# A change to a kernel

A Trainium2 kernel in raw Bass. Each change is traced through the code before it is run; then its result is given, and at the end why.

## The inputs

From the reference program:

~~~python
D_MODEL = 2048
BATCH = 1
SEQ = 256
DEPTH = 2
DEC_BATCH = 8
DEC_SEQ = 16
PAST_LEN = 512
CHUNK = 64
N_MIXERS = 2
N_SB_LAYERS = (DEPTH + 1) // 2
N_POOL_LAYERS = DEPTH // 2
N_HEADS = 16
HEAD_DIM = D_MODEL // N_HEADS
Q_BLOCK = 128
POOL_WINDOWS = (2, 4, 8, 16)
N_POOL_GROUPS = len(POOL_WINDOWS)
POOL_GROUP = D_MODEL // N_POOL_GROUPS
POOL_STATE = max(POOL_WINDOWS) - 1
D_FF = -(-8 * D_MODEL // (3 * 256)) * 256
N_MOD = 6
EPS = 1e-6
kernel_name = 'stickbreak_pool_streaming_encoder_step'
_drawn_inputs = setup_inputs
def setup_inputs(seed: int = 0) -> dict:
    key = jax.random.key(seed)
    ks = jax.random.split(key, 24)
    f32 = jnp.float32
    nrm = lambda k, shape, s: jax.random.normal(k, shape, f32) * s
    return {
        'x_prompt': nrm(ks[0], (BATCH, SEQ, D_MODEL), 1.0),
        'x_sample': nrm(ks[1], (DEC_BATCH, DEC_SEQ, D_MODEL), 1.0),
        'c_prompt': nrm(ks[2], (BATCH, D_MODEL), 1.0),
        'c_sample': nrm(ks[3], (DEC_BATCH, D_MODEL), 1.0),
        'cache_k': nrm(ks[4], (N_SB_LAYERS, DEC_BATCH, PAST_LEN, N_HEADS, HEAD_DIM), 1.0),
        'cache_v': nrm(ks[5], (N_SB_LAYERS, DEC_BATCH, PAST_LEN, N_HEADS, HEAD_DIM), 1.0),
        'state_pool': nrm(ks[6], (N_POOL_LAYERS, DEC_BATCH, POOL_STATE, D_MODEL), 1.0),
        'w_ada': nrm(ks[7], (DEPTH, D_MODEL, N_MOD * D_MODEL), 0.5 * D_MODEL ** -0.5),
        'b_ada': nrm(ks[8], (DEPTH, N_MOD * D_MODEL), 0.01),
        'g_mix': 1.0 + nrm(ks[9], (DEPTH, D_MODEL), 0.01),
        'g_ffn': 1.0 + nrm(ks[10], (DEPTH, D_MODEL), 0.01),
        'w_qkv': nrm(ks[11], (N_SB_LAYERS, D_MODEL, 3 * D_MODEL), D_MODEL ** -0.5),
        'g_q': 1.0 + nrm(ks[12], (N_SB_LAYERS, HEAD_DIM), 0.01),
        'g_k': 1.0 + nrm(ks[13], (N_SB_LAYERS, HEAD_DIM), 0.01),
        'w_o': nrm(ks[14], (N_SB_LAYERS, D_MODEL, D_MODEL), D_MODEL ** -0.5),
        'w_pool': nrm(ks[15], (N_POOL_LAYERS, N_POOL_GROUPS, POOL_GROUP, POOL_GROUP), POOL_GROUP ** -0.5),
        'pool_scale': 1.0 + nrm(ks[16], (N_POOL_LAYERS, D_MODEL), 0.1),
        'w_gate': nrm(ks[17], (DEPTH, D_MODEL, D_FF), D_MODEL ** -0.5),
        'w_up': nrm(ks[18], (DEPTH, D_MODEL, D_FF), D_MODEL ** -0.5),
        'w_down': nrm(ks[19], (DEPTH, D_FF, D_MODEL), D_FF ** -0.5),
    }
def setup_inputs(seed=0):
    import zlib
    import numpy as np
    out = dict(_drawn_inputs(seed))
    spreads = {}
    factors = {'b_ada': 3.338, 'g_mix': 5.613, 'g_ffn': 8.0, 'g_q': 8.0, 'g_k': 5.506}
    for name, (base, spread) in spreads.items():
        noise = np.random.default_rng([zlib.crc32(name.encode()), seed]).standard_normal(out[name].shape)
        drawn = base * np.exp(spread * noise) if base else spread * noise
        out[name] = __import__('jax').numpy.asarray(drawn.astype(out[name].dtype))
    for name, factor in factors.items():
        out[name] = (out[name] * factor).astype(out[name].dtype)
    return out
~~~

## The kernel

This version passes the check below. Parts that the changes do not touch are left out, as marked.

~~~python
from contextlib import ExitStack, contextmanager
import numpy as np
import concourse.bass as bass
from concourse import mybir
f32 = mybir.dt.float32
f32r = mybir.dt.float32r
bf16 = mybir.dt.bfloat16
ACT = mybir.ActivationFunctionType
ALU = mybir.AluOpType
AX = mybir.AxisListType
ds = bass.ds
P = 128
D = 2048
KT = D // P
NH, HD = 16, 128
PROMPT, STREAMS, STEP = 256, 8, 16
SAMPLE = STREAMS * STEP
TOK = PROMPT + SAMPLE
# ... lines 19 to 21 left out
FF = 5632
CHUNKS = FF // 512
NC = 1 + STREAMS
NMOD = 6
MODT = NMOD * D // P
# ... lines 27 to 33 left out
W_O = 2 * (3 * HG - EARLY)
W_FFN0 = W_O + 8
W_POOL = W_FFN0 + 5 * CHUNKS
W_FFN1 = W_POOL + 1
FIRST = (0, 4, 1, 5, 2, 6, 3, 7)
ADA_QKV = len(FIRST)
ADA_O = ADA_QKV + 3 * HG - EARLY
ADA_FFN = ADA_O + 4
ADA_POOL = ADA_FFN + 2 * CHUNKS
ADA_END = NMOD * 2 * D // 512
R_O, R_FFN0, R_POOL = 0, 4, 4 + 4 * CHUNKS
R_FFN1 = R_POOL + 4
# ... lines 46 to 49 left out
class Tally:
    def __init__(self, sem):
        self.sem, self.base, self.n, self.i = sem, 0, 0, None
    def mark(self, instruction):
        instruction.then_inc(self.sem, 1)
        self.n += 1
# ... lines 56 to 69 left out
def encoder_step(nc, x_prompt, x_sample, c_prompt, c_sample, cache_k, cache_v, state_pool,
# ... lines 71 to 75 left out
    with ctx:
        sem_of = {}
        def sem(name):
            sem_of[name] = ctx.enter_context(nc.semaphore(name))
            return sem_of[name]
# ... lines 81 to 83 left out
        def at(offset, name, shape, dt=f32):
            return nc.alloc_sbuf_tensor_at(name, shape, dt, offset=arena_start + offset)
# ... lines 86 to 91 left out
        h_hi, H0 = nxt("h_hi", [P, KT, TOK], f32r)
        h_lo, _ = nxt("h_lo", [P, KT, TOK], f32r)
# ... lines 94 to 96 left out
        act_f, R2 = nxt("act_f", [P, 4, TOK])
        act_hi, _ = nxt("act_hi", [P, 4, TOK], f32r)
        act_lo, _ = nxt("act_lo", [P, 4, TOK], f32r)
        modT, _ = nxt("modT", [P, 2, MODT, NC])
        par, _ = nxt("par", [P, 2 * MODT + 5 * KT])
        coef, _ = nxt("coef", [P, KT, NC])
# ... lines 103 to 105 left out
        ones, _ = nxt("ones", [P, P])
# ... lines 107 to 113 left out
        rsb, _ = nxt("rsb", [P, TOK])
# ... lines 115 to 122 left out
        w_mid = at(R1 + 32768, "w_mid", [P, 4, 4, 512])
        c_rest = at(H0 + 42496, "c_rest", [P, KT, NC])
        xrow = at(H0, "xrow", [P, TT, D])
        crow = at(H0 + 24576, "crow", [NC, D])
        csil = at(H0 + 32768, "csil", [NC, D])
# ... lines 128 to 134 stand in the diff
        sum_a = at(R2 + 4160, "sum_a", [P, 2, EXT])
        sum_b = at(R2 + 8320, "sum_b", [P, 2, EXT])
        urow = at(R2 + 12480, "urow", [P, 2, 256])
        hrow = at(R2 + 14528, "hrow", [STREAMS * STATE, 2, 256])
        u_dense = at(R2 + 16576, "u_dense", [P, 2, SAMPLE])
# ... lines 140 to 152 left out
        bank = ctx.enter_context(nc.psum_tensor("bank", [P, 8, 512], f32))
        early_loaded = [sem(f"early_loaded{s}") for s in range(EARLY)]
        early_hi, early_lo, early_used = sem("early_hi"), sem("early_lo"), sem("early_used")
        ada_loaded, ada_used = [sem(f"ada_loaded{s}") for s in range(4)], sem("ada_used")
# ... lines 157 to 159 left out
        hi_ready, lo_ready, sub_used = sem("hi_ready"), sem("lo_ready"), sem("sub_used")
# ... lines 161 to 164 left out
        cT_done, c_ready, parT_done, par_ready = sem("cT_done"), sem("c_ready"), sem("parT_done"), sem("par_ready")
        top_rest = sem("top_rest")
# ... lines 167 to 173 stand in the diff
        qk_taken, qk_ready, v_taken = sem("qk_taken"), sem("qk_ready"), sem("v_taken")
        stored = [sem("stored_qv"), sem("stored_k")]
# ... lines 176 to 187 left out
        residual_taken = sem("residual_taken")
# ... lines 189 to 197 left out
        def quads(t, k0, n=4):
            v = t[:, k0:k0 + n, :]
            return v[:, :, 0:PROMPT], v[:, :, PROMPT:TOK].rearrange("p k (b t) -> p k b t", b=STREAMS)
        def per_stream(m, n=4):
            return m[:, :, 1:NC].unsqueeze(3).to_broadcast([P, n, STREAMS, STEP])
# ... lines 203 to 213 left out
        def norm_plan(n):
            layer, ffn = n // 2, n % 2
# ... lines 216 to 220 left out
        def other_half(i):
# ... lines 222 to 231 stand in the diff
            def load(W, s, src):
                sp.wait_ge(lo_ready, 4 * W + s - 3)
                sp.dma_start(raw[:, s], src).then_inc(raw_loaded[s], 16)
            def load_first(i, j):
                if i:
                    sp.wait_ge(ada_used, 4 * i + j - 3)
# ... lines 238 to 366 left out
        def _(pool):
            step = Tally(pool_step)
# ... lines 369 to 418 left out
        def _(act):
            step = Tally(act_step)
# ... lines 421 to 425 left out
            def hi(W, subs):
                for s in subs:
                    act.wait_ge(raw_loaded[s], 16 * W + 16)
                    free(W, s)
                    act.activation(w_hi[:, s], raw[:, s], ACT.Copy).then_inc(hi_ready, 1)
            def top(W, subs):
                for s in subs:
                    act.wait_ge(raw_loaded[s], 16 * W + 16)
                    free(W, s)
                    act.activation(w_top[:, s, 0], raw[:, s], ACT.Copy).then_inc(hi_ready, 1)
            def mixed(W, n):
                W, s = unit(W, n)
                if n % 2:
                    top(W, [s])
                else:
                    hi(W, [s])
            def dense(W, n):
                W, s = unit(W, n)
                hi(W, [s])
            def mod_out(used, a, acc_bank, done=sub_used):
                act.wait_ge(done, used)
                if not isinstance(a, int) or a:
                    act.wait_ge(ada_t, a)
                act.activation(mod[:], bank[:, acc_bank, :], ACT.Copy).then_inc(mod_ready, 1)
            def early(d):
                s = d % EARLY
                act.wait_ge(early_loaded[s], 16 * (d // EARLY + 1))
# ... lines 453 to 484 stand in the diff
                src = x_prompt[0, t * P:(t + 1) * P] if t < 2 else x_sample.rearrange("b t n -> (b t) n")
# ... lines 486 to 488 left out
            for i, g in enumerate((g_mix, g_ffn)):
                for l in range(2):
                    r = KT * (2 * i + l)
                    act.dma_start(prow[r:r + KT, 2], g[l].rearrange("(a n) -> a n", n=P)).then_inc(par_loaded, 16)
            act.dma_start(prow[4 * KT:5 * KT, 2], pool_scale[0].rearrange("(a n) -> a n", n=P)).then_inc(par_loaded, 16)
            for i, g in enumerate((g_q, g_k)):
                act.dma_start(gqk[:, i], g[0:1, :].to_broadcast([P, HD])).then_inc(gqk_loaded, 16)
# ... lines 496 to 498 left out
            for t in range(TT):
                if t >= 2:
                    act.wait_ge(row_summed, t - 1)
                act.activation(row_sq[:, t % 2], xrow[:, t], ACT.Square).then_inc(row_squared, 1)
            mod_out(4, 0, 6, ada_used)
            for i in range(1, 12, 2):
                t, q = i // 4, i % 4
                act.wait_ge(xT_done, i + 1)
                act.activation(x[:, 4 * q:4 * q + 4, t * P:(t + 1) * P],
                               bank[:, i % 6].rearrange("p (k c) -> p k c", k=4), ACT.Copy).then_inc(xT_act, 1)
# ... lines 509 to 520 stand in the diff
                else:
                    act.wait_ge(sub_used, 8 * (n - EARLY) + 7)
            def square_heads(n):
# ... lines 524 to 527 left out
                act.activation(sq[:], bank[:, qkv_half(n):qkv_half(n) + 3, :], ACT.Square).then_inc(qksq_ready, 1)
            def values_out(n):
# ... lines 530 to 532 left out
                act.activation(qkv_out[:, 0], bank[:, qkv_half(n):qkv_half(n) + 3, :], ACT.Copy).then_inc(v_taken, 1)
# ... lines 534 to 579 left out
            with loop(act, 0, HG, {step: 8}) as g:
# ... lines 581 to 628 left out
                act.activation(h_hi[:, ds(g * 4, 4), PROMPT:TOK], o_f[:], ACT.Copy).then_inc(ofhi_ready, 1)
            act.wait_ge(o_split, HG + 1)
            for n in range(4):
# ... lines 632 to 653 stand in the diff
                mixed(W, 10); mod_out(4 * W + 8, a, 3); mixed(W, 11)
                for n in range(12, 16):
                    mixed(W, n)
                dense(W, 16); dense(W, 17)
                for m in range(4):
# ... lines 659 to 666 stand in the diff
                gate_out(4 * W + 4)
                dense(W, 7)
                for n in range(8, 11):
                    dense(W, n)
                for m in range(4):
                    acts_hi(c, m)
                dense(W, 11)
                if not last:
                    for n in range(12, 16):
# ... lines 676 to 683 stand in the diff
                act.dma_start(hrow[:, j % 2], hist_rows[:, 256 * j:256 * j + 256]).then_inc(hist_loaded[j % 2], 16)
            load_hist(0)
            load_hist(1)
            for j in range(8):
                act.wait_ge(hist_done, j + 1)
                hist = ext_views(ext)[2]
                act.wait_ge(xr_ready, XR[2] + j + 1)
                act.activation(hist, bank[:, 1, 0:240].rearrange("p (k b t) -> p k b t", k=2, b=STREAMS),
                               ACT.Copy).then_inc(hist_taken, 1)
# ... lines 693 to 696 left out
                act.wait_ge(hs_ready, XR[2] + j + 1)
                act.activation(u_dense[:].rearrange("p k (b t) -> p k b t", b=STREAMS), ext_views(ext)[1], ACT.Copy).then_inc(u_ready, 1)
# ... lines 699 to 703 left out
                act.activation(urow[:], bank[:, 0, :].rearrange("p (t n) -> p t n", t=2), ACT.Copy).then_inc(uT_taken, 1)
                act.wait_ge(dif_ready, j + 1)
                dif = (sum_b, sum_a, sum_b, sum_a)[j // 2]
                act.activation(h_hi[:, 2 * j:2 * j + 2, :], dif[:, :, 0:TOK], ACT.Copy).then_inc(difhi_ready, 1)
# ... lines 708 to 715 stand in the diff
            for i in range(1, 12, 2):
                t, q = i % TT, i // TT
                act.wait_ge(yT_done, i + 1)
                act.activation(yrow[:, t, q * 512:(q + 1) * 512], bank[:, i % 6], ACT.Copy).then_inc(y_act, 1)
        @block.vector
        def _(dve):
            step = Tally(dve_step)
            def own():
                dve.wait_ge(dve_step, step.value())
            def lo(W, subs):
                for s in subs:
                    dve.wait_ge(hi_ready, 4 * W + s + 1)
                    dve.tensor_tensor(w_lo[:, s], raw[:, s], w_hi[:, s].bitcast(f32), ALU.subtract).then_inc(lo_ready, 1)
            def mid(W, s):
                dve.wait_ge(hi_ready, 4 * W + s + 1)
                dve.tensor_tensor(w_mid[:, s], raw[:, s], w_top[:, s, 0], ALU.subtract).then_inc(lo_ready, 1)
                dve.wait_ge(lo_ready, 4 * W + s + 1)
                dve.tensor_tensor(w_top[:, s, 1], w_mid[:, s], mid_top(s), ALU.subtract).then_inc(top_rest, 1)
            def mixed(W, n):
                W, s = unit(W, n)
                if n % 2:
                    mid(W, s)
                else:
                    lo(W, [s])
            def dense(W, n):
                W, s = unit(W, n)
                lo(W, [s])
            def mod_in(a, t_bank, part=None):
# ... lines 744 to 746 left out
                dve.tensor_tensor(modA[:, m, :],
                                  bank[:, t_bank, 0:4 * NC].rearrange("p (k c) -> p k c", k=4),
                                  bias, ALU.add).then_inc(ada_done, 1)
            def norm_coef(n, k0=0, tiles=KT):
                scale, _, gain, layer = norm_plan(n)
                dve.wait_ge(ada_done, (k0 // 2 + 2, ADA_O + 2, ADA_POOL, ADA_END)[n])
# ... lines 753 to 792 stand in the diff
                step.mark(dve.tensor_tensor(tmp_s[:].rearrange("p k (b t) -> p k b t", b=STREAMS),
                                            ps[:, :, PROMPT:TOK].rearrange("p k (b t) -> p k b t", b=STREAMS),
                                            per_stream(mod), ALU.mult))
                for k in range(4):
                    xv = x[:, m0 + k, 0:PROMPT]
# ... lines 798 to 800 left out
                dve.tensor_tensor(xs, xs, tmp_s[:], ALU.add).then_inc(residual_taken, 1)
            ADD = 5
            def c_pieces():
                dve.tensor_copy(c32[:, :, 0:NC], c_cols).then_inc(c32_ready, 1)
                dve.wait_ge(c32_ready, 2)
                dve.tensor_tensor(c_rest[:], c_cols, c32[:, :, 0:NC], ALU.subtract).then_inc(c32_ready, 1)
# ... lines 807 to 809 left out
                dve.tensor_tensor(c32[:, :, 2 * NC:3 * NC], c_rest[:], c32[:, :, NC:2 * NC], ALU.subtract).then_inc(c32_ready, 1)
            def early(d):
                s = d % EARLY
                dve.wait_ge(early_hi, d + 1)
                dve.tensor_tensor(w_lo[:, s], early_raw[:, s], w_hi[:, s].bitcast(f32), ALU.subtract).then_inc(early_lo, 1)
            dve.memset(c_all[:, KT * NC:], 0.0).then_inc(c_ready, 1)
# ... lines 816 to 831 left out
            dve.tensor_scalar(row_sum[:, 0:TT], row_sum[:, 0:TT], 1.0 / D, EPS, ALU.mult, ALU.add).then_inc(row_summed, 1)
            dve.wait_ge(parT_done, 1)
            dve.tensor_copy(par[:], bank[:, 7, 0:2 * MODT + 5 * KT]).then_inc(par_ready, 1)
# ... lines 835 to 842 left out
            for t in range(TT):
                dve.tensor_scalar(diag[:, t], ident[:], row_sum[:, t:t + 1], None, ALU.mult).then_inc(diag_ready, 1)
# ... lines 845 to 849 left out
            for g in range(4):
                i = 2 * g
                if g:
                    mod_in(i, 7, FIRST[i]); early(i)
# ... lines 854 to 861 stand in the diff
            dve.wait_ge(gqk_loaded, 32)
# ... lines 863 to 866 left out
            def head_vars(n):
# ... lines 868 to 871 left out
                dve.tensor_scalar(r, r, 1.0 / HD, EPS, ALU.mult, ALU.add).then_inc(qkvar_ready, 1)
            def head_gain(n):
# ... lines 874 to 878 left out
                dve.tensor_tensor(out, ps, gain, ALU.mult).then_inc(qk_taken, 1)
            def head_scale(n):
                r, _, out = head_views(n)
                count = 2 * (n // 3) + n % 3 + 1
                dve.wait_ge(qkrs_ready, count)
# ... lines 884 to 916 left out
            with loop(dve, 0, HG, {step: 8}) as g:
# ... lines 918 to 995 left out
                dve.tensor_tensor(o_f[:], o_f[:], o_new[:], ALU.add).then_inc(of_ready, 1)
                dve.wait_ge(ofhi_ready, g + 1)
                k = ds(g * 4, 4)
                dve.tensor_tensor(h_lo[:, k, PROMPT:TOK], o_f[:], h_hi[:, k, PROMPT:TOK].bitcast(f32), ALU.subtract).then_inc(o_split, 1)
            own()
            for n in range(4):
                mixed(W_O, n)
            for i in range(4):
                W = W_O + 2 * i
# ... lines 1005 to 1011 stand in the diff
                dve.wait_ge(sub_used, 4 * W + 7)
                if i:
                    dve.wait_ge(residual_taken, i)
                add_quad(4 * (i % 2), 4 * i, 0, GATE1)
                if i < 3:
# ... lines 1017 to 1024 stand in the diff
                    if m < 3:
                        dve.wait_ge(up_tile, 3 * c + m + 1)
                    else:
                        dve.wait_ge(sub_used, used)
                    dve.tensor_tensor(act_f[:, m], act_f[:, m], bank[:, m, 0:TOK], ALU.mult).then_inc(act_f_ready, 1)
            def down_add(used, s, r, layer):
# ... lines 1031 to 1037 stand in the diff
                for n in range(12, 16):
                    mixed(W, n)
                dense(W, 16); dense(W, 17)
                times_up(c, 4 * W + 15)
                dense(W, 18)
                mod_in(a + 1, 3)
                dense(W, 19)
# ... lines 1045 to 1051 stand in the diff
                times_up(c, 4 * W + 8)
                dense(W, 11)
                for s in range(4):
                    if not last:
                        dense(W, 12 + s)
# ... lines 1057 to 1067 stand in the diff
                add_quad(4, 4 * s, 1, GATE1)
            u_p, u_s, _ = ext_views(ext)
            def mixer_input(j):
                own()
# ... lines 1072 to 1075 left out
                if j == 0:
                    step.mark(dve.memset(ext[:, :, 0:STATE], 0.0))
                step.mark(dve.tensor_tensor(u_p, xp, rsb[:, 0:PROMPT].unsqueeze(1).to_broadcast([P, 2, PROMPT]), ALU.mult))
                rs_s = rsb[:, PROMPT:TOK].rearrange("p (b t) -> p b t", b=STREAMS).unsqueeze(1).to_broadcast([P, 2, STREAMS, STEP])
                dve.tensor_tensor(u_s, xs, rs_s, ALU.mult).then_inc(xr_ready, 1)
                dve.wait_ge(xr_ready, 8 + j + 1)
                step.mark(dve.tensor_tensor(u_s, u_s, per_stream(coef[:, 2 * j:2 * j + 2, :], 2), ALU.mult))
# ... lines 1083 to 1088 stand in the diff
                dve.wait_ge(hist_taken, j + 1)
                dve.wait_ge(u_ready, j + 1)
                if j:
                    dve.wait_ge(dif_split, j)
                src, span = ext, 1
# ... lines 1094 to 1107 left out
                dve.tensor_tensor(d_p[:, :, 0:16], d_p[:, :, 0:16], u_p[:, :, 0:16], ALU.subtract).then_inc(dif_ready, 1)
                if j < 7:
                    mixer_input(j + 1)
                if j % 2:
# ... lines 1112 to 1122 stand in the diff
            for i in range(0, 12, 2):
                t, q = i % TT, i // TT
# ... lines 1125 to 1127 left out
        def _(pe):
# ... lines 1129 to 1132 left out
            def ada_block(i, acc_bank, first=False):
                if not first:
                    pe.wait_ge(mod_ready, i if i < ADA_QKV else ADA_POOL + i - ADA_QKV)
                for j in range(4):
# ... lines 1137 to 1141 left out
                    last.then_inc(ada_used, 1)
            def ada_sub(W, n, a, j, acc_bank):
# ... lines 1144 to 1153 left out
                last.then_inc(sub_used, 1)
            def ada_turn(a, t_bank, weights=fold3):
                pe.wait_ge(mod_ready, a + 1)
                if not isinstance(a, int) or a:
                    pe.wait_ge(ada_done, a)
                for t in range(4):
# ... lines 1160 to 1174 stand in the diff
                                       act_h[:, k0 + k, :], act_l[:, k0 + k, :], start and k == 0, stop and k == 3)
                last.then_inc(sub_used, 1)
            def tile_features(W, n, m, b0, act_h, act_l, k0, start, stop):
# ... lines 1178 to 1184 left out
            def to_tokens(W, n, b0, j):
                W, s = unit(W, n)
                pe.wait_ge(lo_ready, 4 * W + s + 1)
                pe.wait_ge(h_ready, j + 1)
# ... lines 1189 to 1227 left out
            def early(d, turn=None):
                s, j = d % EARLY, d // EARLY
                pe.wait_ge(early_lo, d + 1)
                pe.wait_ge(h_ready, j + 1)
                for k in range(4):
                    if k == 2 and turn is not None:
                        ada_turn(turn, 7, fold)
                    kt = 4 * j + k
                    for t in range(TT):
                        cols = slice(t * P, (t + 1) * P)
                        out = bank[:, 3 * s + t, :]
                        pe.matmul(out, h_hi[:, kt, cols], w_hi[:, s, k], start=(kt == 0), stop=False)
                        pe.matmul(out, h_hi[:, kt, cols], w_lo[:, s, k], start=False, stop=False)
                        last = pe.matmul(out, h_lo[:, kt, cols], w_hi[:, s, k], start=False, stop=(kt == KT - 1))
                last.then_inc(early_used, 1)
# ... lines 1243 to 1374 left out
            for i in range(4):
                W, a = W_O + 2 * i, ADA_O + i
                b0 = 4 * (i % 2)
                for j in range(4):
                    if i and j == 0:
# ... lines 1380 to 1384 left out
                        last.then_inc(sub_used, 1)
                        pe.wait_ge(residual_taken, i)
# ... lines 1387 to 1392 left out
            def up_tail(W, n):
                for m in range(4):
                    last = tile_features(W, n, m, 0, h_hi, h_lo, 12, False, True)
                    last.then_inc(up_tile if m < 3 else sub_used, 1)
            def down_rest(W, n, r):
                for s in range(1, 4):
                    if s >= 2:
                        pe.wait_ge(residual_taken, r + s - 1)
                    to_features(W, n + s, down_bank(s), act_hi, act_lo, 0, True, True)
# ... lines 1402 to 1409 stand in the diff
                for m in range(4):
                    if m == 3:
                        pe.wait_ge(mod_ready, a + 1)
                    last = tile_features(W, 8, m, 0, h_hi, h_lo, 0, True, False)
                last.then_inc(sub_used, 1)
                pe.wait_ge(gate_taken, c + 1)
                ada_turn(a, 4)
                ada_sub(W, 9, a + 1, 0, 7)
                for j in (1, 2):
                    to_features(W, 8 + 2 * j, 0, h_hi, h_lo, 4 * j, False, False)
                    ada_sub(W, 9 + 2 * j, a + 1, j, 7)
                up_tail(W, 14)
                ada_sub(W, 15, a + 1, 3, 7)
                w, s = unit(W, 16)
                pe.wait_ge(lo_ready, 4 * w + s + 1)
                pe.wait_ge(ada_done, a + 1)
                for k in range(4):
                    pe.wait_ge(act_ready, 4 * c + k + 1)
                    for m in range(3):
                        cols = slice(m * P, (m + 1) * P)
                        product(bank[:, 4 + m, 0:TOK], w_hi[:, s, k, cols], w_lo[:, s, k, cols],
                                act_hi[:, k, :], act_lo[:, k, :], k == 0, k == 3)
                ada_turn(a + 1, 3)
                last = tile_features(W, 16, 3, 4, act_hi, act_lo, 0, True, True)
                last.then_inc(sub_used, 1)
                pe.wait_ge(ada_done, a + 2)
                down_rest(W, 16, r)
# ... lines 1437 to 1444 stand in the diff
                up_tail(W, 7)
# ... lines 1446 to 1448 left out
                for k in range(4):
                    pe.wait_ge(act_ready, 4 * c + k + 1)
                    for m in range(4):
                        cols = slice(m * P, (m + 1) * P)
                        last = product(bank[:, 4 + m, 0:TOK], w_hi[:, s, k, cols], w_lo[:, s, k, cols],
                                       act_hi[:, k, :], act_lo[:, k, :], k == 0, k == 3)
                last.then_inc(sub_used, 1)
# ... lines 1456 to 1462 stand in the diff
                pe.wait_ge(hist_loaded[j % 2], 16 * (j // 2 + 1))
# ... lines 1464 to 1468 left out
            def map_group(s):
                pe.wait_ge(dif_split, 2 * s + 2)
                if s:
                    pe.wait_ge(residual_taken, R_POOL + s)
# ... lines 1473 to 1475 left out
            for j in range(8):
# ... lines 1477 to 1487 left out
                elif j:
                    ada_block(ADA_QKV + j // 2, 2)
# ... lines 1490 to 1496 stand in the diff
            for i in range(12):
                t, q = i % TT, i // TT
                if i == 0:
                    pe.wait_ge(residual_taken, R_END)
# ... lines 1501 to 1525 left out
~~~

## The check

Each version is built for the chip and then run in the instruction-level simulator with its race detector on. The run must end, and the outputs must be finite and agree with the reference within bounds. A version can fail by a data race, a semaphore race, a deadlock, NaN or inf, wrong values, a read of memory that it has not written, or a refusal by the build. The simulator fills memory that was never written with NaN and refuses most reads of bytes that still belong to an earlier tile.

## Change 1, to the kernel above

~~~diff
--- before.py
+++ after.py
@@ -128,7 +128,8 @@
         prow = at(H0 + 40960, "prow", [96, 3, P])
         yrow = at(H0, "yrow", [P, TT, D])
         nbuf = at(R2, "nbuf", [P, 2, 4, TOK])
-        sq_sum = at(R2 + 12288, "sq_sum", [P, 4, TOK])
+        sq_rows = at(H0, "sq_rows", [P, KT, TOK])
+        sq_early = at(H0 + KT * TOK * 4, "sq_early", [P, TOK])
         sq = at(R2, "sq", [P, TT, 512])
         qkv_out = at(R2 + 6144, "qkv_out", [P, 2, TT, 512])
         ext = at(R2, "ext", [P, 2, EXT])
@@ -167,7 +168,7 @@
         c32_ready = sem("c32_ready")
         mod_ready, ada_t, ada_done = sem("mod_ready"), sem("ada_t"), sem("ada_done")
         sq_ready, quad_summed, sq_used = sem("sq_ready"), sem("quad_summed"), sem("sq_used")
-        var_ready, std_ready = sem("var_ready"), sem("std_ready")
+        var_ready, std_ready, half_ready = sem("var_ready"), sem("std_ready"), sem("half_ready")
         xr_ready, hs_ready, hhi_ready, h_ready = sem("xr_ready"), sem("hs_ready"), sem("hhi_ready"), sem("h_ready")
         dve_step, act_step = sem("dve_step"), sem("act_step")
         qksq_ready, qkvar_ready, qkrs_ready = sem("qksq_ready"), sem("qkvar_ready"), sem("qkrs_ready")
@@ -222,10 +223,13 @@
             return 4 * (1 - i % 2)
         def qkv_half(n):
             return 3 * (n % 2)
-        BETWEEN_1 = [[], [2], [3], []]
-        BETWEEN_3 = [[0], [1], [2], [3]]
-        XR, HR = (0, 4, 8, 16), (0, 4, 8, 8)
-        STAT_BANK = (None, 2, 4, 4)
+        BETWEEN = (None, ([], [2], [3], []), None, ([], [2], [3], []))
+        XR, HH, HR = (0, 4, 9, 17), (0, 4, 9, 9), (0, 4, 8, 8)
+        STAT_BANK = (None, 2, 4, 1)
+        def squares(n, g):
+            return sq_rows[:, 4 * g:4 * g + 4] if n == 3 else nbuf[:, g % 2 if n == 1 else 0]
+        def early_sum(n):
+            return sq_early if n == 3 else rsb
         block = ctx.enter_context(nc.Block())
         @block.sync
         def _(sp):
@@ -453,32 +457,33 @@
                 if d >= EARLY:
                     act.wait_ge(early_used, d - EARLY + 1)
                 act.activation(w_hi[:, s], early_raw[:, s], ACT.Copy).then_inc(early_hi, 1)
-            def norm_stats(n):
-                for g in range(4):
-                    act.wait_ge(residual_taken, (R_FFN0, R_POOL, R_FFN1)[n - 1] - 3 + g)
-                    if n >= 2:
-                        act.wait_ge(sub_used, 4 * (W_POOL, W_FFN1)[n - 2])
-                    if g >= 2:
-                        act.wait_ge(quad_summed, 4 * (n - 1) + g - 1)
-                    act.activation(nbuf[:, g % 2], x[:, 4 * g:4 * g + 4, :], ACT.Square).then_inc(sq_ready, 1)
+            def square(n, g):
+                act.wait_ge(residual_taken, (R_FFN0, R_POOL, R_FFN1)[n - 1] - 3 + g)
+                reuse = {1: 2, 2: 1}.get(n)
+                if reuse and g >= reuse:
+                    act.wait_ge(quad_summed, 4 * (n - 1) + g + 1 - reuse)
+                act.activation(squares(n, g), x[:, 4 * g:4 * g + 4, :], ACT.Square).then_inc(sq_ready, 1)
+            def root(n):
                 act.wait_ge(var_ready, n)
                 act.activation(rsb[:], rsb[:], ACT.Sqrt).then_inc(std_ready, 1)
-            def norm_apply(n, W, between):
-                for g in range(4):
-                    for s in between[g]:
+            def norm_apply(n, W):
+                for f in range(2):
+                    norm_tiles(n, 2 * f, 2, f + 1)
+                for g in range(1, 4):
+                    for s in BETWEEN[n][g]:
                         (mixed if n == 1 else dense)(W, s)
-                    norm_quad(n, g)
-            def norm_quad(n, g):
+                    norm_tiles(n, 4 * g, 4, g + 2)
+            def norm_tiles(n, m0, tiles, count):
                 _, shift, _, layer = norm_plan(n)
-                act.wait_ge(xr_ready, XR[n] + g + 1)
-                for k in range(4):
-                    v = nbuf[:, g % 2, k, 0:PROMPT]
-                    m = 4 * g + k
+                act.wait_ge(xr_ready, XR[n] + count)
+                nb = nbuf[:, m0 // 4 % 2, m0 % 4:m0 % 4 + tiles]
+                for k in range(tiles):
+                    m, v = m0 + k, nb[:, k, 0:PROMPT]
                     step.mark(act.activation(v, v, ACT.Identity, bias=modT[:, layer, shift + m, 0:1],
                                              scale=coef[:, m, 0:1]))
                 act.wait_ge(act_step, step.value())
-                act.wait_ge(hs_ready, XR[n] + g + 1)
-                act.activation(h_hi[:, 4 * g:4 * g + 4, :], nbuf[:, g % 2], ACT.Copy).then_inc(hhi_ready, 1)
+                act.wait_ge(hs_ready, XR[n] + count)
+                act.activation(h_hi[:, m0:m0 + tiles, :], nb, ACT.Copy).then_inc(hhi_ready, 1)
             act.dma_start(crow[0:1], c_prompt).then_inc(c_loaded, 16)
             act.dma_start(crow[1:NC], c_sample).then_inc(c_loaded, 16)
             for t in range(TT):
@@ -509,12 +514,12 @@
             act.wait_ge(row_summed, TT + 1)
             act.activation(row_sum[:, 0:TT], row_sum[:, 0:TT], ACT.Sqrt).then_inc(root_ready, 1)
             mod_out(8, 1, 6, ada_used)
-            norm_quad(0, 0)
+            norm_tiles(0, 0, 4, 1)
             early(0); early(1)
             for g in range(1, 4):
                 i = 2 * g
                 mod_out(4 * i + 4, i, 6, ada_used); early(i)
-                mod_out(4 * i + 8, i + 1, 6, ada_used); norm_quad(0, g); early(i + 1)
+                mod_out(4 * i + 8, i + 1, 6, ada_used); norm_tiles(0, 4 * g, 4, g + 1); early(i + 1)
             def block_done(n):
                 if n < EARLY:
                     act.wait_ge(early_used, 7 + n)
@@ -632,22 +637,26 @@
                 mixed(W_O, n)
             for i in range(4):
                 W = W_O + 2 * i
-                for n in range(4, 10):
+                mixed(W, 4); mixed(W, 5)
+                if i:
+                    square(1, i - 1)
+                for n in range(6, 10):
                     mixed(W, n)
                 if i < 3:
                     mixed(W, 10)
                 mod_out(4 * W + 8, ADA_O + i, other_half(i) + 3)
                 if i < 3:
                     mixed(W, 11)
-            norm_stats(1)
-            norm_apply(1, W_FFN0, BETWEEN_1)
+            square(1, 3)
+            root(1)
+            norm_apply(1, W_FFN0)
             def acts_hi(c, m):
                 act.wait_ge(act_f_ready, 4 * c + m + 1)
                 act.activation(act_hi[:, m], act_f[:, m], ACT.Copy).then_inc(act_hi_ready, 1)
             def gate_out(used):
                 act.wait_ge(sub_used, used)
                 act.activation(act_f[:], bank[:, 4:8, 0:TOK], ACT.Silu).then_inc(gate_taken, 1)
-            def mixed_chunk(W, c, a, following):
+            def mixed_chunk(W, c, a, following, last=False):
                 for n in range(4, 10):
                     mixed(W, n)
                 gate_out(4 * W + 7)
@@ -659,8 +668,10 @@
                     acts_hi(c, m)
                 mod_out(4 * W + 16, a + 1, 7)
                 dense(W, 18); dense(W, 19)
-                for n in range(20, 24):
-                    following(W, n)
+                for s in range(4):
+                    following(W, 20 + s)
+                    if last:
+                        square(2, s)
             def dense_chunk(W, c, last=False):
                 for n in range(4, 7):
                     dense(W, n)
@@ -676,8 +687,8 @@
                         dense(W, n)
             with act.Fori(0, CHUNKS - 1) as c:
                 mixed_chunk(W_FFN0 + c * 5, c, ADA_FFN + c * 2, mixed)
-            mixed_chunk(W_FFN0 + 5 * (CHUNKS - 1), CHUNKS - 1, ADA_FFN + 2 * (CHUNKS - 1), dense)
-            norm_stats(2)
+            mixed_chunk(W_FFN0 + 5 * (CHUNKS - 1), CHUNKS - 1, ADA_FFN + 2 * (CHUNKS - 1), dense, last=True)
+            root(2)
             def load_hist(j):
                 if j >= 2:
                     act.wait_ge(hist_done, j - 1)
@@ -708,8 +719,11 @@
                 if j % 2 == 0:
                     i = ADA_QKV + j // 2
                     mod_out(4 * i + 4, ADA_POOL + j // 2, 2, ada_used)
-            norm_stats(3)
-            norm_apply(3, W_FFN1, BETWEEN_3)
+                if j == 6:
+                    square(3, 0)
+            square(3, 1); dense(W_FFN1, 0); square(3, 2); dense(W_FFN1, 1); square(3, 3)
+            root(3)
+            norm_apply(3, W_FFN1)
             with act.Fori(0, CHUNKS - 1) as c:
                 dense_chunk(W_FFN1 + c * 3, c + CHUNKS)
             dense_chunk(W_FFN1 + 3 * (CHUNKS - 1), 2 * CHUNKS - 1, last=True)
@@ -753,40 +767,55 @@
                 step.mark(dve.scalar_tensor_tensor(coef[:, k0:k0 + tiles], modT[:, layer, scale + k0:scale + k0 + tiles, :], 1.0,
                                                    parG[:, gain + k0:gain + k0 + tiles].unsqueeze(2).to_broadcast([P, tiles, NC]),
                                                    ALU.add, ALU.mult))
+            def square_sum(n, g):
+                sq4, early = squares(n, g), early_sum(n)
+                dve.wait_ge(sq_ready, 4 * (n - 1) + g + 1)
+                step.mark(dve.tensor_tensor(sq4[:, 0:2], sq4[:, 0:2], sq4[:, 2:4], ALU.add))
+                own()
+                if g == 0:
+                    dve.tensor_tensor(early[:], sq4[:, 0], sq4[:, 1], ALU.add).then_inc(quad_summed, 1)
+                elif g < 3:
+                    step.mark(dve.tensor_tensor(sq4[:, 0], sq4[:, 0], sq4[:, 1], ALU.add))
+                    own()
+                    dve.wait_ge(quad_summed, 4 * (n - 1) + g)
+                    dve.tensor_tensor(early[:], early[:], sq4[:, 0], ALU.add).then_inc(quad_summed, 1)
+                else:
+                    dve.tensor_tensor(sq4[:, 0], sq4[:, 0], sq4[:, 1], ALU.add).then_inc(quad_summed, 1)
             def norm_root(n):
-                for g in range(4):
-                    dve.wait_ge(sq_ready, 4 * (n - 1) + g + 1)
-                    dve.tensor_reduce(sq_sum[:, g], nbuf[:, g % 2].rearrange("p k t -> p t k"), AX.X, ALU.add).then_inc(quad_summed, 1)
                 dve.wait_ge(sq_used, n)
                 dve.tensor_scalar(rsb[:], bank[:, STAT_BANK[n], 0:TOK], 1.0 / D, EPS, ALU.mult, ALU.add).then_inc(var_ready, 1)
                 dve.wait_ge(std_ready, n)
                 step.mark(dve.reciprocal(rsb[:], rsb[:]))
                 own()
-            def norm_scale(n, g):
+            def norm_scale(n, m0, tiles, count):
                 _, shift, _, layer = norm_plan(n)
-                nb = nbuf[:, g % 2]
-                dve.tensor_tensor(nb, x[:, 4 * g:4 * g + 4, :], rsb[:].unsqueeze(1).to_broadcast([P, 4, TOK]),
+                nb = nbuf[:, m0 // 4 % 2, m0 % 4:m0 % 4 + tiles]
+                dve.tensor_tensor(nb, x[:, m0:m0 + tiles, :], rsb[:].unsqueeze(1).to_broadcast([P, tiles, TOK]),
                                   ALU.mult).then_inc(xr_ready, 1)
-                dve.wait_ge(xr_ready, XR[n] + g + 1)
+                dve.wait_ge(xr_ready, XR[n] + count)
                 s = nb[:, :, PROMPT:TOK].rearrange("p k (b t) -> p k b t", b=STREAMS)
-                step.mark(dve.tensor_tensor(s, s, per_stream(coef[:, 4 * g:4 * g + 4, :]), ALU.mult))
+                step.mark(dve.tensor_tensor(s, s, per_stream(coef[:, m0:m0 + tiles, :], tiles), ALU.mult))
                 own()
-                m = shift + 4 * g
-                dve.tensor_tensor(s, s, per_stream(modT[:, layer, m:m + 4, :]), ALU.add).then_inc(hs_ready, 1)
-            def norm_split(n, g):
-                dve.wait_ge(hhi_ready, HR[n] + g + 1)
-                dve.tensor_tensor(h_lo[:, 4 * g:4 * g + 4, :], nbuf[:, g % 2], h_hi[:, 4 * g:4 * g + 4, :].bitcast(f32),
-                                  ALU.subtract).then_inc(h_ready, 1)
-            def norm_apply(n, W, between):
-                for g in range(5):
-                    if g < 4:
-                        if g >= 2:
-                            dve.wait_ge(h_ready, HR[n] + g - 1)
-                        norm_scale(n, g)
-                        for s in between[g]:
-                            (mixed if n == 1 else dense)(W, s)
-                    if g:
-                        norm_split(n, g - 1)
+                m = shift + m0
+                dve.tensor_tensor(s, s, per_stream(modT[:, layer, m:m + tiles, :], tiles), ALU.add).then_inc(hs_ready, 1)
+            def norm_split(n, m0, tiles, count, done=h_ready):
+                dve.wait_ge(hhi_ready, HH[n] + count)
+                dve.tensor_tensor(h_lo[:, m0:m0 + tiles, :], nbuf[:, m0 // 4 % 2, m0 % 4:m0 % 4 + tiles],
+                                  h_hi[:, m0:m0 + tiles, :].bitcast(f32), ALU.subtract).then_inc(done, 1)
+            def norm_apply(n, W):
+                norm_scale(n, 0, 2, 1)
+                norm_scale(n, 2, 2, 2)
+                norm_split(n, 0, 2, 1, half_ready)
+                norm_split(n, 2, 2, 2)
+                for g in range(1, 4):
+                    if g >= 2:
+                        dve.wait_ge(h_ready, HR[n] + g - 1)
+                    norm_scale(n, 4 * g, 4, g + 2)
+                    for s in BETWEEN[n][g]:
+                        (mixed if n == 1 else dense)(W, s)
+                    if g >= 2:
+                        norm_split(n, 4 * g - 4, 4, g + 1)
+                norm_split(n, 12, 4, 5)
             def add_quad(b0, m0, layer, gate):
                 ps = bank[:, b0:b0 + 4, 0:TOK]
                 mod = modT[:, layer, gate + m0:gate + m0 + 4, :]
@@ -854,8 +883,8 @@
                 mod_in(i + 1, 7, FIRST[i + 1])
                 norm_coef(0, 4 * g, 4)
                 own()
-                norm_scale(0, g)
-                norm_split(0, g)
+                norm_scale(0, 4 * g, 4, g + 1)
+                norm_split(0, 4 * g, 4, g + 1)
                 if not g:
                     early(0)
                 early(i + 1)
@@ -1005,7 +1034,10 @@
                 mixed(W, 4)
                 if i:
                     mod_in(ADA_O + i - 1, other_half(i))
-                for n in range(5, 10):
+                mixed(W, 5); mixed(W, 6)
+                if i:
+                    square_sum(1, i - 1)
+                for n in range(7, 10):
                     mixed(W, n)
                 if i < 3:
                     mixed(W, 10)
@@ -1017,8 +1049,9 @@
                     mixed(W, 11)
             mod_in(ADA_O + 3, other_half(3))
             norm_coef(1)
+            square_sum(1, 3)
             norm_root(1)
-            norm_apply(1, W_FFN0, BETWEEN_1)
+            norm_apply(1, W_FFN0)
             def times_up(c, used):
                 dve.wait_ge(gate_taken, c + 1)
                 for m in range(4):
@@ -1031,7 +1064,7 @@
                 dve.wait_ge(sub_used, used)
                 dve.wait_ge(residual_taken, r + s)
                 add_quad(down_bank(s), 4 * s, layer, GATE2)
-            def mixed_chunk(W, c, a, layer, r, following):
+            def mixed_chunk(W, c, a, layer, r, following, last=False):
                 for n in range(4, 12):
                     mixed(W, n)
                 mod_in(a, 4)
@@ -1045,7 +1078,10 @@
                 dve.wait_ge(ada_done, a + 2)
                 for s in range(4):
                     down_add(4 * W + 17 + s, s, r, layer)
-                    following(W, 20 + s)
+                    if not last or s < 3:
+                        following(W, 20 + s)
+                    if last and s < 3:
+                        square_sum(2, s)
             def dense_chunk(W, c, r, last=False):
                 for n in range(4, 11):
                     dense(W, n)
@@ -1057,11 +1093,12 @@
                     down_add(4 * W + 9 + s, s, r, 1)
             with loop(dve, 0, CHUNKS - 1, {step: 4 * ADD}) as c:
                 mixed_chunk(W_FFN0 + c * 5, c, ADA_FFN + c * 2, 0, R_FFN0 + c * 4, mixed)
-            mixed_chunk(W_FFN0 + 5 * (CHUNKS - 1), CHUNKS - 1, ADA_FFN + 2 * (CHUNKS - 1), 0, R_FFN0 + 4 * (CHUNKS - 1), dense)
+            mixed_chunk(W_FFN0 + 5 * (CHUNKS - 1), CHUNKS - 1, ADA_FFN + 2 * (CHUNKS - 1), 0, R_FFN0 + 4 * (CHUNKS - 1), dense, last=True)
             norm_coef(2)
-            norm_root(2)
             gate = modT[:, 1, GATE1:GATE1 + KT, :]
             step.mark(dve.tensor_tensor(gate, gate, parG[:, 4 * KT:5 * KT].unsqueeze(2).to_broadcast([P, KT, NC]), ALU.mult))
+            square_sum(2, 3)
+            norm_root(2)
             def pooled(s):
                 dve.wait_ge(sub_used, 4 * W_POOL + s + 1)
                 dve.wait_ge(residual_taken, R_POOL + s)
@@ -1083,6 +1120,7 @@
                 own()
                 dve.tensor_tensor(u_s, u_s, per_stream(modT[:, 1, SHIFT1 + 2 * j:SHIFT1 + 2 * j + 2, :], 2), ALU.add).then_inc(hs_ready, 1)
             mixer_input(0)
+            dense(W_FFN0 + 5 * (CHUNKS - 1), 23)
             for j in range(8):
                 g, w = j // 2, WINDOWS[j // 2]
                 dve.wait_ge(hs_ready, 8 + j + 1)
@@ -1112,11 +1150,13 @@
                     mod_in(ADA_POOL + j // 2, 3)
                 if j >= 3 and j % 2:
                     pooled(g - 1)
+            norm_coef(3)
+            square_sum(3, 0); square_sum(3, 1); dense(W_FFN1, 0); square_sum(3, 2); dense(W_FFN1, 1)
             pooled(3)
+            square_sum(3, 3)
             dve.wait_ge(pool_stored, 16 * 9 * 8)
-            norm_coef(3)
             norm_root(3)
-            norm_apply(3, W_FFN1, BETWEEN_3)
+            norm_apply(3, W_FFN1)
             with loop(dve, 0, CHUNKS - 1, {step: 4 * ADD}) as c:
                 dense_chunk(W_FFN1 + c * 3, c + CHUNKS, R_FFN1 + c * 4)
             dense_chunk(W_FFN1 + 3 * (CHUNKS - 1), 2 * CHUNKS - 1, R_FFN1 + 4 * (CHUNKS - 1), last=True)
@@ -1160,15 +1200,17 @@
                     last = pe.matmul(bank[:, t_bank, t * NC:(t + 1) * NC], mod[:, t * P:(t + 1) * P], weights[:], start=True, stop=True)
                 last.then_inc(ada_t, 1)
             def norm_stats(n):
-                stat_bank = STAT_BANK[n]
-                for g in range(4):
-                    pe.wait_ge(quad_summed, 4 * (n - 1) + g + 1)
-                    last = pe.matmul(bank[:, stat_bank, 0:TOK], ones[:], sq_sum[:, g], start=(g == 0), stop=(g == 3))
-                last.then_inc(sq_used, 1)
-            def to_features(W, n, b0, act_h, act_l, k0, start, stop):
+                out = bank[:, STAT_BANK[n], 0:TOK]
+                pe.wait_ge(quad_summed, 4 * n - 1)
+                pe.matmul(out, ones[:], early_sum(n)[:], start=True, stop=False)
+                pe.wait_ge(quad_summed, 4 * n)
+                pe.matmul(out, ones[:], squares(n, 3)[:, 0], start=False, stop=True).then_inc(sq_used, 1)
+            def to_features(W, n, b0, act_h, act_l, k0, start, stop, second_half=None):
                 W, s = unit(W, n)
                 pe.wait_ge(lo_ready, 4 * W + s + 1)
                 for k in range(4):
+                    if k == 2 and second_half:
+                        pe.wait_ge(h_ready, second_half)
                     for m in range(4):
                         cols = slice(m * P, (m + 1) * P)
                         last = product(bank[:, b0 + m, 0:TOK], w_hi[:, s, k, cols], w_lo[:, s, k, cols],
@@ -1402,8 +1444,11 @@
             def mixed_chunk(W, c, a, r, hr):
                 pe.wait_ge(residual_taken, r - 1)
                 for j in range(4):
-                    pe.wait_ge(h_ready, hr + j + 1)
-                    to_features(W, 2 * j, 4, h_hi, h_lo, 4 * j, j == 0, j == 3)
+                    if j:
+                        pe.wait_ge(h_ready, hr + j + 1)
+                    else:
+                        pe.wait_ge(half_ready, 1)
+                    to_features(W, 2 * j, 4, h_hi, h_lo, 4 * j, j == 0, j == 3, None if j else hr + 1)
                     if j == 0:
                         pe.wait_ge(residual_taken, r)
                     ada_sub(W, 2 * j + 1, a, j, 3)
@@ -1437,8 +1482,11 @@
             def dense_chunk(W, c, r, hr):
                 pe.wait_ge(residual_taken, r - 1)
                 for j in range(4):
-                    pe.wait_ge(h_ready, hr + j + 1)
-                    to_features(W, j, 4, h_hi, h_lo, 4 * j, j == 0, j == 3)
+                    if j:
+                        pe.wait_ge(h_ready, hr + j + 1)
+                    else:
+                        pe.wait_ge(half_ready, 2)
+                    to_features(W, j, 4, h_hi, h_lo, 4 * j, j == 0, j == 3, None if j else hr + 1)
                 pe.wait_ge(residual_taken, r)
                 for j in range(3):
                     to_features(W, 4 + j, 0, h_hi, h_lo, 4 * j, j == 0, False)
@@ -1456,7 +1504,6 @@
                 down_rest(W, 8, r)
             with pe.Fori(0, CHUNKS) as c:
                 mixed_chunk(W_FFN0 + c * 5, c, ADA_FFN + c * 2, R_FFN0 + c * 4, 4)
-            pe.wait_ge(residual_taken, R_POOL)
             norm_stats(2)
             u_p, u_s, _ = ext_views(ext)
             def turn_history(j):
@@ -1490,7 +1537,6 @@
                 if j >= 2 and j % 2 == 0:
                     map_group(j // 2 - 1)
             map_group(3)
-            pe.wait_ge(residual_taken, R_FFN1)
             norm_stats(3)
             with pe.Fori(0, CHUNKS) as c:
                 dense_chunk(W_FFN1 + c * 3, c + CHUNKS, R_FFN1 + c * 4, 8)
~~~

### Trace

1. Hunks, in order.
 - Buffers: `sq_sum` goes; `sq_rows` sits at H0 over `h_hi`, `sq_early` at H0+24576 over the start of `h_lo`.
 - Semaphores: `half_ready` is new.
 - Tables: XR goes from (0,4,8,16) to (0,4,9,17); HH (0,4,9,9) is new; HR is kept; STAT_BANK[3] goes from 4 to 1; BETWEEN replaces two tables.
 - ScalarE: `square`, `root`, `norm_tiles` (first quad in two halves); squares move into the W_O loop, the last mixed chunk and the pool loop.
 - VectorE: `square_sum` replaces the reduce; `norm_scale`/`norm_split` take tile counts; sub 23 moves behind `mixer_input(0)`; sums are placed between other work.
 - TensorE: `norm_stats` uses two matmuls; `to_features` gets a wait at k==2; chunks wait on `half_ready`; two `residual_taken` waits go.

2. W_O loop, norm 1. ScalarE waits `residual_taken` at 4-3+(i-1)=i; the quad of iteration i-1 gives exactly i, at the end of VectorE's iteration i-1. VectorE needs `mixed` 4, 5, 6 before `square_sum(1, i-1)`. ScalarE emits 4, 5, the square, then 6, and the residual that the square needs is already counted. No cycle. Reuse of slot 0 by g=2 waits `quad_summed` 0+2+1-2=1, the first sum. g=3 waits 2. Those close. Whether DMAs out of `qkv_out` (R2+6144) end before square(1,1) rests on left-out lines; the residual count it waits for is the same as before.

3. `square_sum` itself. The first add is marked and followed by `own()`. For g=1 and 2 the second add is marked, `own()` follows, and `quad_summed` is waited at 4(n-1)+g, so `early` from the previous quad has landed. TensorE reads the early sum at `quad_summed` 4n-1 and row 0 of quad 3 at 4n. `norm_root` rewrites `rsb` only after `sq_used`. Closed.

4. Does TensorE start the statistic in a bank still being read? n=1: bank 2, after sum 3, which follows `add_quad(0, 8, ...)`, the last reader of banks 0 to 3 there; the quad of i=3 is in 4 to 7, and the modulation turn for `other_half(3)`=0 is in bank 0. n=2: bank 4, after `square_sum(2,2)`, which follows `down_add` s=2. `down_bank` is left out, but s=0 is written to banks 4+m, and the wait `r + s - 1` for s>=2 fits alternation, so s=3 is in banks 0 to 3. n=3: bank 1. `pooled(3)` reads 4 to 7, and `hist_taken` 8 was waited by VectorE before sum 3. Closed on what is printed.

5. Last mixed chunk. r=R_POOL-4, so `down_add` 0 gives R_POOL-3, which is square(2,0)'s threshold. Square g>=1 waits `quad_summed` 4+g: 5, 6, 7. Sub 23's hi part is done by ScalarE before square(2,3); VectorE's lo part comes later, needed only by `map_group(3)`. No cycle. `nbuf` slot 0 is `act_f`, whose values were split before TensorE could make s=0's product. Closed.

6. Norm 3 over `h_hi` and `h_lo`. Could `square(3, g)` overwrite differences that `map_group(g)` still reads? It waits `residual_taken` R_FFN1-3+g = R_POOL+1+g, given by `pooled(g)`, which waits `sub_used` 4*W_POOL+g+1. `pooled(0)` is at j=3, (1) at 5, (2) at 7, (3) after the loop, before `square_sum(3,3)`. `sq_early` covers only tile 0 of `h_lo`, used by group 0. The new `h_hi` tiles follow `sq_used`, `var_ready` and the scaling. Closed.

7. Halved first quad, n=1. Before it `xr_ready`, `hs_ready` and `hhi_ready` stand at 4. Five `norm_scale` calls (tiles 0, 2, 4, 8, 12; counts 1 to 5) bring `xr_ready` and `hs_ready` to 9. `norm_split` waits HH+count: 5 to 9. `h_ready` gets 4 increments, 5 to 8, and `half_ready` gets 1. TensorE waits `half_ready` 1 for tiles 0 and 1, `h_ready` 5 at k==2, then 6, 7, 8. For n=3 HR=8 and `half_ready` 2 agree. Closed.

8. The extra increment must be matched at every absolute use of `xr_ready` and `hs_ready`. ScalarE's pool loop uses `XR[2] + j + 1` = 10+j, which follows the table. VectorE's `mixer_input` is printed unchanged and no hunk touches its line:
 `dve.tensor_tensor(u_s, xs, rs_s, ALU.mult).then_inc(xr_ready, 1)`
 `dve.wait_ge(xr_ready, 8 + j + 1)`
 `step.mark(dve.tensor_tensor(u_s, u_s, per_stream(coef...), ALU.mult))`
 At j=0 the counter is 9 before the first line and 10 after it. The wait asks for 9, so it passes at once. At j=3 it is 12 before, 13 after, wait 12. At j=7: 16 before, 17 after, wait 16. In each trip the wait is met by the preceding increment. In the old code 8 stood before j=0 and 9 was the producing write.

9. Does anything else order that read of `u_s`? The producer carries only `xr_ready`; it is not marked on `dve_step`. The only instruction between it and the in-place multiply is the stale wait, and `own()` comes after the multiply. The Trainium skill's VectorE page ("DVE Perf Modes") says that the pipeline drain does not make a same-engine read-after-write safe. So the write and read of `u_s` have no order.

10. The same constant sits in the window loop: `dve.wait_ge(hs_ready, 8 + j + 1)`. `hs_ready` is 9 after norm 1 and 10 after `mixer_input(0)`; the wait for 9 is already met. Later `hist_taken` and `u_ready` waits do reach `hs_ready` through ScalarE's `XR[2] + j + 1`, so the sums themselves are still ordered by `u_ready`. The fault of step 9 has no such detour.

11. Weighing. Norm 1 and the FFN chunks close; counts, slots and banks agree there. The first fault met is in `mixer_input(0)`, certain on every schedule: the semaphore threshold stayed at 8+j+1 while its base rose to 9. No deadlock comes of it, since the wait is too weak. The race detector should report VectorE's read and write of `ext` against its unawaited write. The forecast is a data race.

Verdict before the run: it fails with a data race (chance of passing: 4 in 100).

### Result

The version failed with a data race.

~~~text
RaceCondition: Single-core race (core 0)
READ(ext_93) without proper synchronization with prior op WRITE(ext_93) which is DVE instruction #1184, but this READ is only synchronized with DVE instructions through #1181.
Prior Instruction I-3934 : DVE TensorTensor out=[dt.float32@ext_93_set+286:[[1038, 128], [519, 2], [31, 8], [1, 16]]] in=[dt.float32@x_49_set+256:[[6144, 128], [384, 2], [1, 128]], dt.float32@rsb_72_set+256:[[384, 128], [0, 2], [1, 128]]] op=AluOpType.mult  update:S[xr_ready]++1
Current Instruction I-3936 : DVE TensorTensor wait:S[xr_ready]>=9 out=[dt.float32@ext_93_set+286:[[1038, 128], [519, 2], [31, 8], [1, 16]]] in=[dt.float32@ext_93_set+286:[[1038, 128], [519, 2], [31, 8], [1, 16]], dt.float32@coef_60_set+1:[[144, 128], [9, 2], [1, 8], [0, 16]]] op=AluOpType.mult  update:S[dve_step]++1
~~~

## Trying a fix

Steps 8 and 9 found it: I-3936 reads `ext_93` after `xr_ready` >= 9, while I-3934, DVE #1184, supplies the tenth count; synchronization reaches only #1181. The repair takes the base from `XR[2]`, also at step 10's `hs_ready` wait.

~~~diff
--- before.py
+++ after.py
@@ -1116,5 +1116,5 @@
                 rs_s = rsb[:, PROMPT:TOK].rearrange("p (b t) -> p b t", b=STREAMS).unsqueeze(1).to_broadcast([P, 2, STREAMS, STEP])
                 dve.tensor_tensor(u_s, xs, rs_s, ALU.mult).then_inc(xr_ready, 1)
-                dve.wait_ge(xr_ready, 8 + j + 1)
+                dve.wait_ge(xr_ready, XR[2] + j + 1)
                 step.mark(dve.tensor_tensor(u_s, u_s, per_stream(coef[:, 2 * j:2 * j + 2, :], 2), ALU.mult))
                 own()
@@ -1124,5 +1124,5 @@
             for j in range(8):
                 g, w = j // 2, WINDOWS[j // 2]
-                dve.wait_ge(hs_ready, 8 + j + 1)
+                dve.wait_ge(hs_ready, XR[2] + j + 1)
                 dve.wait_ge(hist_taken, j + 1)
                 dve.wait_ge(u_ready, j + 1)
~~~

Both waits now ask for 10+j, exactly the count that `mixer_input(j)` produces, up to 17 at j=7. Norm 3 starts at `XR[3]`, also 17, so no wait asks for too much and no deadlock follows. The remaining risk is a fault hidden behind the first one: a stale base in a left-out line of the pool loop, or the reuse of `h_hi` and `h_lo` for the squares. The printed orderings support both, so a pass is expected. Chance of passing: 84 in 100.

The patched version passed the check.

The passing run shows that the check finds no other fault behind the first one. The patch cures the fault and gives up nothing of the change; it was not run on a chip. The `hs_ready` line was not tested alone, and step 10 shows that `u_ready` already ordered the sums. The forecast says "The printed orderings support both", but for a stale base in a left-out line no printed line could; only the run answers that.

## Why change 1 failed

The deciding rule is the race detector's: a same-engine read-after-write on VectorE must be ordered by a wait that covers the write or by an explicit drain; by the skill's VectorE page the automatic pipeline drain does not make it safe. Before the change the base was 8, so the same literal named the producing write.

The page's measured stale cases are a `[P,1]` scalar and a copied tail. This same-order, full-length reread is neither, so actual harm on a chip is possible but unsettled (not run).

The trace in hindsight. The forecast of a data race was right, and steps 8 and 9 decided it.

Three side remarks are false, none touching the verdict:
- Step 4 calls `add_quad(0, 8, ...)` "the last reader of banks 0 to 3 there". At i=3, `mod_out` still reads bank 3 and `mod_in` bank 0; the phrase holds for bank 2.
- Step 5 says the lo part of sub 23 is "needed only by `map_group(3)`". The sync engine's `load` also waits on `lo_ready`.
- Step 10 says "`hist_taken` and `u_ready` waits do reach `hs_ready`". The `hist_taken` activation waits `xr_ready`; only `u_ready` goes through `hs_ready`.

Step 10's weak `hs_ready` wait is raised in the patched version too. Steps 2 and 4 leaned partly on left-out lines.

To carry over. When a change adds an increment to a counting semaphore, recompute every later absolute threshold on it, including literals in unchanged code such as `8 + j + 1`. A wait left one too low can remove the only order between two dependent VectorE instructions.
